# A change to a kernel

A Trainium2 kernel in raw Bass. Each change is traced through the code before it is run; then its result is given, and at the end why.

## The inputs

From the reference program:

~~~python
D_MODEL = 1024
BATCH = 1
SEQ = 256
DEPTH = 1
CHUNK = 64
N_META = 16
HEAD_DIM = 64
Q_BLOCK = 128
POOL_WINDOWS = (2, 4, 8, 16)
N_POOL_GROUPS = 4
POOL_WIDTH = D_MODEL // 4
POOL_GROUP = POOL_WIDTH // N_POOL_GROUPS
FOX_HEADS = (3 * D_MODEL // 8) // HEAD_DIM
FOX_WIDTH = FOX_HEADS * HEAD_DIM
SB_HEADS = (3 * D_MODEL // 8) // HEAD_DIM
SB_WIDTH = SB_HEADS * HEAD_DIM
MIX_WIDTH = POOL_WIDTH + FOX_WIDTH + SB_WIDTH
IN_WIDTH = POOL_WIDTH + 3 * FOX_WIDTH + FOX_HEADS + 3 * SB_WIDTH
IN_SPLITS = (
    POOL_WIDTH,
    POOL_WIDTH + FOX_WIDTH,
    POOL_WIDTH + 2 * FOX_WIDTH,
    POOL_WIDTH + 3 * FOX_WIDTH,
    POOL_WIDTH + 3 * FOX_WIDTH + FOX_HEADS,
    POOL_WIDTH + 3 * FOX_WIDTH + FOX_HEADS + SB_WIDTH,
    POOL_WIDTH + 3 * FOX_WIDTH + FOX_HEADS + 2 * SB_WIDTH,
)
D_FF = ((8 * D_MODEL // 3 + 255) // 256) * 256
EPS = 1e-6
DEPTH_2 = 2
D_FF_2 = 4 * D_MODEL
CONV_CH = D_MODEL // 2
CONV_WIDTH = 31
ATTN_HEAD_DIM = 64
MOBA_BLOCK = 256
def setup_inputs(seed=0):
    out = dict(first_inputs(seed))
    for name, value in second_inputs(seed + 1).items():
        if name != "x":
            out[name + "_2"] = value
    return out
def setup_inputs(seed=0):
    import zlib
    import numpy as np
    out = dict(_drawn_inputs(seed))
    spreads = {}
    factors = {'mix_norm_2': 2.914,
     'ab_ln_g_2': 13.902,
     'ab_ln_b_2': 29.233,
     'c_conv_b_2': 22.279,
     'c_b_r_2': 64.0,
     'c_b_i_2': 28.981,
     'mlp_norm_2': 5.035}
    for name, (base, spread) in spreads.items():
        noise = np.random.default_rng([zlib.crc32(name.encode()), seed]).standard_normal(out[name].shape)
        drawn = base * np.exp(spread * noise) if base else spread * noise
        out[name] = __import__('jax').numpy.asarray(drawn.astype(out[name].dtype))
    for name, factor in factors.items():
        out[name] = (out[name] * factor).astype(out[name].dtype)
    return out
~~~

## The kernel

This version passes the check below. Parts that the changes do not touch are left out, as marked.

~~~python
from contextlib import ExitStack
import concourse.bass as bass
from concourse import mybir
F32 = mybir.dt.float32
F32R = mybir.dt.float32r
ALU = mybir.AluOpType
ACT = mybir.ActivationFunctionType
AX = mybir.AxisListType.X
P = 128
DM = 1024
KC = DM // P
SEQ = 256
NMETA = 16
T1 = NMETA + SEQ
EPS = 1e-6
BIG = 1.0e30
FOX_HEADS = SB_HEADS = 6
HD = 64
QSCALE = HD ** -0.5
POOL_W = 256
FOX_W = FOX_HEADS * HD
MOBA_HEADS = 8
CONV_T = 31
CONV_C = 4
SHIFTS = 4
CONV_Q = 8
CONV_X = SEQ + SHIFTS * (CONV_Q - 1)
# ... lines 28 to 42 left out
IN3 = MLP2 + 2 * FF2
OUT3 = IN3 + 16
MLP3 = OUT3 + KC
NSLABS = MLP3 + 2 * FF2
EARLY = tuple(n + i for n in (IN1, MLP1, IN2, MLP2, IN3, MLP3) for i in range(2)) + (IN2 - 1, IN3 - 1)
EARLY_LO = tuple(n + i for n in (MLP1, IN2, MLP2, IN3, MLP3) for i in (-1, 0)) + (IN1,)
QF, KF, VF, PU, QS, KS, VS = 0, 3, 6, 9, 11, 14, 17
def in1_scale(d):
    return QSCALE if QF <= d < KF or QS <= d < KS else 1.0
def in1_lo(d):
    return NMETA if QF < d < KF or QS <= d < KS else 0
IN1_ORDER = (QF, KF, VF, QF + 1, KF + 1, VF + 1, QF + 2, KF + 2, VF + 2, PU, PU + 1, QS, KS, KS + 1, VS, QS + 1, KS + 2,
             VS + 1, VS + 2, QS + 2)
FOX_READY = 7
ROW1_SLOT = 14
# ... lines 58 to 62 left out
GLU_ORDER = (0, 2, 1, 3)
TAPS_COLUMN, TAPS_SLOT = {6: 2, 7: 2, 8: 2, 9: 2, 10: 2}, (3, 3, 3, 3, 3, 2, 2, 2)
IN2_STEP = {1: 9, 2: 13, 3: 17, 4: 10, 6: 14, 7: 18, 8: 11, 10: 15, 11: 19}
OUT2 = IN2 + 20
PAIR_CHUNK = (0, 1, 2, 7)
CONV_CHUNK = 3
# ... lines 69 to 79 stand in the diff
E_IN2 = E_MLP1 + 2 * FF1
E_MLP2 = E_IN2 + 20
E_IN3 = E_MLP2 + FF2
E_MLP3 = E_IN3 + 16
(ACC_OUT1, ACC_MLP1, ACC_OUT2, ACC_MLP2, ACC_OUT3, ACC_MLP3) = range(6)
(A_NORM1, A_MIX1, A_NORM2, A_MIX0, A_CAT2, A_MLP0, A_MIXC, A_LRU, A_MLPC) = range(9)
(F_MIX1, F_CAT2, F_CONV, F_LRU) = range(4)
# ... lines 87 to 90 left out
PAR = (("norm1", KC), ("norm2", KC), ("final_norm", KC), ("mix_norm_2", 2 * KC), ("mlp_norm_2", 2 * KC),
       ("final_norm_2", KC), ("c_conv_b_2", KC), ("c_b_r_2", KC), ("c_b_i_2", KC), ("c_lambda_2", KC),
       ("pool_scale", 2), ("fox_out_gain", 3), ("sb_out_gain", 3), ("ab_ln_g_2", CONV_C), ("ab_ln_b_2", CONV_C),
       ("c_conv_w_2", LRU_T * KC), ("ab_conv_w_2", CONV_T * CONV_C))
# ... lines 95 to 103 left out
FOX_S, MOBA_S = FOX_HEADS, MOBA_HEADS
FOX_U, MOBA_U = 2 * FOX_S, 2 * MOBA_S
FL_P = HD + FOX_HEADS
FOX_N = (NMETA + P, NMETA + SEQ)
# ... lines 108 to 110 left out
def build(nc, slabs, xT, par_in, fbias_in, poolw_in, gatew_in, convw_in, out):
    with ExitStack() as ctx:
# ... lines 113 to 116 left out
        bank = [ctx.enter_context(nc.psum_tensor(f"bank{i}", [P, 512], F32)) for i in range(8)]
        gemm_bank = bank[0:2]
        acc_bank = bank[2:6]
        stat_bank = bank[6]
        aux_bank = bank[7]
        def half(b, j):
            return b[:, SEQ * (j % 2):SEQ * (j % 2) + SEQ]
        def slot_bank(u):
            return acc_bank[3] if u % 2 else gemm_bank[0]
        def col_bank(i):
            return aux_bank if i == 2 else gemm_bank[i % 2]
        def in1_bank(i):
            return acc_bank[0] if i == 3 else col_bank(i)
# ... lines 130 to 133 left out
        af = sb("af", [P, KC, SEQ])
# ... lines 135 to 137 left out
        gg, half_gb = sb("gg", [P, KC]), sb("half_gb", [P, 2 * CONV_C])
        std = sb("std", [P, T1])
        rstd = sb("rstd", [P, T1])
        r1, ln_r = sb("r1", [P, SEQ]), sb("ln_r", [P, SEQ])
        proj = sb("proj", [P, 20, T1])
        hidhi = sb("hidhi", [P, 4, SEQ], F32R)
        hidlo = sb("hidlo", [P, 4, SEQ], F32R)
# ... lines 145 to 154 left out
        dist = sb("dist", [P, 2, SEQ])
# ... lines 156 to 163 left out
        hidg = ssb[:, :, 0:SEQ]
        hidu = prob[:, 0:2, 0:SEQ]
        probT = sb("probT", [P, 2, 3 * P])
        y = sb("y", [P, KC, SEQ])
        hid, hid2 = y[:, 0:2, :], y[:, 2:4, :]
        zpad = sb("zpad", [P, CONV_C, CONV_X + SHIFTS])
        t8 = sb("t8", [P, KC, SEQ])
        cv = t8[:, 0:CONV_C, :]
        n_convw, n_zsh = CONV_C * 4 * CONV_Q * 32, CONV_C * 4 * CONV_X
        shared = sb("shared", [P, n_convw + n_zsh])
        convw = shared[:, 0:n_convw].rearrange("p (k g q m) -> p k g q m", k=CONV_C, g=4, q=CONV_Q)
        zsh = shared[:, n_convw:n_convw + n_zsh].rearrange("p (k g x) -> p k g x", k=CONV_C, g=4)
# ... lines 176 to 189 left out
        pd = first_only(P, 2, SEQ)
# ... lines 191 to 198 left out
        hi_done, lo_done, slab_used = sem("hi_done"), sem("lo_done"), sem("slab_used")
        gemm_evac, acc_ready, prod_ready = sem("gemm_evac"), sem("acc_ready"), sem("prod_ready")
# ... lines 201 to 206 left out
        af_ready, ahi_ready, alo_ready = sem("af_ready"), sem("ahi_ready"), sem("alo_ready")
        act_hid, hid_hi, hid_lo = sem("act_hid"), sem("hid_hi"), sem("hid_lo")
        fl_x, fl_ln, cum_ready, cum_t = sem("fl_x"), sem("fl_ln"), sem("cum_ready"), sem("cum_t")
        vT, v_ready = sem("vT"), sem("v_ready")
        s_ready, s_biased, m_ready, p_ready = sem("s_ready"), sem("s_biased"), sem("m_ready"), sem("p_ready")
        p_normed, pT, pT_copied, o_ready = sem("p_normed"), sem("pT"), sem("pT_copied"), sem("o_ready")
# ... lines 213 to 222 left out
        z_shifted = [sem(f"z_shifted{i}") for i in range(CONV_C)]
# ... lines 224 to 235 left out
        sb_bank = (aux_bank, gemm_bank[1])
        sum_bank = (aux_bank[:, :].rearrange("p (a b) -> p a b", a=2),
                    gemm_bank[1][:, 0:2 * (SBW - SEQ)].rearrange("p (a b) -> p a b", a=2))
        sbo_bank = (half(gemm_bank[0], 0), half(gemm_bank[0], 1), half(aux_bank, 0))
        sbs_bank = (half(gemm_bank[0], 0), half(gemm_bank[0], 1), half(aux_bank, 1))
# ... lines 241 to 243 left out
        def row_operand(s, k):
            if s == A_LRU and k < 2:
# ... lines 246 to 268 left out
        def _(pool):
# ... lines 270 to 320 left out
            pool.wait_ge(gemm_evac, E_IN1 + 2 + IN1_ORDER.index(PU + 1))
# ... lines 322 to 346 left out
            pool.wait_ge(conv, CONV_C - 1)
# ... lines 348 to 357 left out
            pool.wait_ge(o_ready, FOX_S + MOBA_S)
# ... lines 359 to 362 left out
            for j in range(KC):
                pool.wait_ge(lru_gate, 2 * j + 2)
                pool.tensor_tensor(y[:, j, :], y[:, j, :], af[:, j, :], ALU.mult).then_inc(lru_ix, 1)
# ... lines 366 to 368 left out
        def _(act):
# ... lines 370 to 377 left out
            def split(n, q=0):
                act.wait_ge(raw_loaded[n % R], 16 * (n // R + (1 if n % R >= 2 else 0) + q))
                if n >= R:
                    act.wait_ge(slab_used, n + R * q - R + 1)
                act.activation(whi[:, n % R, :, :], raw[:, n % R, :, :], ACT.Copy).then_inc(hi_done, 1)
            def split_ahead(n, q=0):
                if n not in EARLY and n + LOOKAHEAD < NSLABS:
                    split(n + LOOKAHEAD, q)
# ... lines 386 to 396 left out
            def residual_hi(i, lo=NMETA):
                for k in range(KC):
                    act.wait_ge(h_ready, KC * (i - 1) + k + 1)
                    if i < N_FINAL:
                        g = GAIN[i] + k
                        act.activation(ahi[:, k, lo:], h[:, k, lo:], ACT.Copy, scale=par[:, g:g + 1]).then_inc(ahi_ready, 1)
                        for j in (SQUARES_CHUNKS if i in (N_MIX0, N_MIXC) else SQUARES_ROWS).get(k, ()):
# ... lines 404 to 419 left out
            def operand_hi(s, f, k):
                act.wait_ge(af_ready, KC * f + k + 1)
                act.activation(row_operand(s, k)[0], af[:, k, :], ACT.Copy).then_inc(ahi_ready, 1)
            def values(i, dst, bank):
                act.wait_ge(vT, i + 1)
                act.activation(vtok[:, 0:2, dst:dst + P], bank[:, 0:2 * P].rearrange("p (a b) -> p a b", a=2), ACT.Copy)
                act.activation(vtok[0:NMETA, 2, dst:dst + P], bank[0:NMETA, 2 * P:3 * P], ACT.Copy).then_inc(v_ready, 1)
# ... lines 427 to 437 left out
            def transposed(s, s0, copies):
                act.wait_ge(pT, s + 1)
                if s >= 1:
                    act.wait_ge(o_ready, s0 + s)
                copies(s % 2).then_inc(pT_copied, 1)
            def fox_transposed(s, hd):
                full, m = P * (s % 2 + 1), NMETA
                act.wait_ge(fox_T, 2 * s + hd + 1)
                if s >= 1:
                    act.wait_ge(o_ready, s)
                act.activation(probT[:, hd, 0:full], acc_bank[2][:, 0:full], ACT.Copy)
                act.activation(probT[0:m, hd, full:full + P], acc_bank[2][0:m, full:full + P], ACT.Copy).then_inc(fox_T_copied, 1)
            def moba_copies(t):
                full = P * (t + 1)
                return act.activation(probT[:, :, 0:full], stat_bank[:, :].rearrange("p (a b) -> p a b", a=2)[:, :, 0:full],
                                      ACT.Copy)
            exp_ln_tables()
            act.wait_ge(par_loaded, 16)
            for i in range(PIECES):
                act.wait_ge(x_loaded[i], 16)
                for k in (2 * i, 2 * i + 1):
                    g = GAIN[N_NORM1] + k
                    act.activation(ahi[:, k, :], h[:, k, :], ACT.Copy, scale=par[:, g:g + 1]).then_inc(ahi_ready, 1)
                for b in range(2):
                    act.wait_ge(piece_loaded[b][i], 16)
                    act.activation(whi[:, b, 2 * i:2 * i + 2, :], raw[:, b, 2 * i:2 * i + 2, :], ACT.Copy)\
# ... lines 464 to 471 left out
            for n in range(IN1, IN1 + FOX_READY + 1):
                split_ahead(n)
# ... lines 474 to 483 left out
            act.activation(tri_r[:, :], tri[:, :], ACT.Copy).then_inc(sb_ones, 1)
            act.activation(ones_r[:, :], ones[:, :], ACT.Copy).then_inc(sb_ones, 1)
            values(0, 0, acc_bank[2])
            values(1, P, acc_bank[3])
            for u in range(ROW1_SLOT + KC):
                if u == ROW1_SLOT:
                    act.wait_ge(slab_used, OUT1)
                    operand_hi(A_MIX1, F_MIX1, 0)
                if 1 <= u < ROW1_SLOT:
                    split_ahead(IN1 + FOX_READY + u)
                elif u >= ROW1_SLOT:
                    split_ahead(OUT1 + u - ROW1_SLOT)
                if 2 <= u <= FOX_U + 1:
                    fox_transposed(u // 2 - 1, u % 2)
                if u in SB_COPY:
                    p = SB_COPY[u]
                    act.wait_ge(sbo_ready, p + 1)
                    act.activation(y[:, 5 + p, :], sbo_bank[p], ACT.Copy).then_inc(sbo_copied, 1)
                    act.wait_ge(sbo_copied, p + 1)
                    act.activation(sq[:, 3 + p, NMETA:], y[:, 5 + p, :], ACT.Square).then_inc(sb_sq, 1)
                if u in FOX_COPY:
                    p = FOX_COPY[u]
                    act.wait_ge(o_ready, 2 * p + 2)
                    act.activation(y[:, 2 + p, :], half(stat_bank, p), ACT.Copy).then_inc(o_copied, 1)
                    act.wait_ge(o_copied, p + 1)
                    act.activation(sq[:, p, NMETA:], y[:, 2 + p, :], ACT.Square).then_inc(hsq, 1)
                if u == 4:
                    values(2, 2 * P, aux_bank)
                if u == 12:
                    values(3, FOX_W, acc_bank[0])
                    values(4, FOX_W + P, acc_bank[1])
                if u == 13:
                    values(5, FOX_W + 2 * P, acc_bank[0])
# ... lines 517 to 526 left out
                if u in SB_HI:
# ... lines 528 to 531 left out
                    act.activation(sbhi, sbs, ACT.Copy).then_inc(sb_hi, 1)
# ... lines 533 to 544 left out
                if u >= ROW1_SLOT and u + 1 < ROW1_SLOT + KC:
                    operand_hi(A_MIX1, F_MIX1, u + 1 - ROW1_SLOT)
            residual_hi(N_NORM2)
            split_early(MLP1)
            norm_factor(N_NORM2, stat_bank[:, 0:SEQ])
            def swiglu(f, n, q=0, row=True):
                split_ahead(n, 3 * q)
                act.wait_ge(gemm_evac, E_MLP1 + 2 * f + 1 + 8 * q)
                act.activation(hid[:, f % 2, :], hidg[:, f % 2, :], ACT.Silu).then_inc(act_hid, 1)
                if f == FF1 - 1:
                    split_ahead(n + 1, 3 * q)
                act.wait_ge(prod_ready, f + 1 + 4 * q)
                act.activation(hidhi[:, hid_buf(f, FF1 - 1), :], hid2[:, f % 2, :], ACT.Copy).then_inc(hid_hi, 1)
                if f < FF1 - 1:
                    split_ahead(n + 1, 3 * q)
                if f >= 1 and row:
                    split_ahead(n + 2, 3 * q)
# ... lines 562 to 570 left out
            split_ahead(IN2 - 2)
# ... lines 572 to 578 left out
            for i in range(len(IN2_FIRST)):
                split_ahead(IN2 + i)
                if i in (1, 3, 5, 7):
                    k = GLU_ORDER[i // 2]
                    act.wait_ge(gemm_evac, E_IN2 + i + 1)
                    act.activation(sq[:, k, NMETA:], proj[:, 4 + k, NMETA:], ACT.Sigmoid).then_inc(glu, 1)
            exp_ln_tables()
            act.wait_ge(plain_stat, 1)
            act.wait_ge(rstd_ready, RS0[N_MIX0] + 1)
# ... lines 588 to 602 stand in the diff
                        act.activation(vtok[:, 0:2, P * pair:P * pair + P],
# ... lines 604 to 613 stand in the diff
                    act.activation(cv[:, GLU_ORDER[i], :], half(acc_bank[3], i), ACT.Copy).then_inc(conv, 1)
                if u == LN_MEAN_STEP:
# ... lines 616 to 641 stand in the diff
            def squared_relu(f, n, e0, q=0, row=True):
                split_ahead(n, q)
                act.wait_ge(gemm_evac, e0 + f + 1 + 2 * q)
                if f == 2:
                    act.wait_ge(slab_used, n + 2)
                act.activation(hidhi[:, hid_buf(f, FF2 - 1), :], hid[:, f % 2, :], ACT.Square).then_inc(hid_hi, 1)
                if f >= 2 and row:
                    split_ahead(n + 1, q)
            def squared_relu_mlp(base, e0):
                for f in range(3):
                    squared_relu(f, base + f, e0)
                split_ahead(base + 4)
# ... lines 654 to 659 left out
                split_ahead(base + 2 * FF2 - 2)
            squared_relu_mlp(MLP2, E_MLP2)
            residual_hi(N_MIXC)
            split_early(IN3)
            norm_factor(N_MIXC, stat_bank[:, 0:SEQ])
            def gates(k):
                act.wait_ge(lru_sum, k + 1)
                for g, (dst, name) in enumerate(((sq[:, k, NMETA:], "c_b_r_2"), (y[:, k, :], "c_b_i_2"))):
                    b = COL[name] + k
                    act.activation(dst, half(acc_bank[k % 4], g), ACT.Sigmoid, bias=par[:, b:b + 1]).then_inc(lru_gate, 1)
# ... lines 670 to 673 left out
            def gelus(j0, j1):
                act.wait_ge(gemm_evac, E_IN3 + KC + j1)
                act.activation(proj[:, j0:j1, NMETA:], proj[:, j0:j1, NMETA:], ACT.Gelu_apprx_tanh).then_inc(lru_gelu, j1 - j0)
            for i in range(2 * KC):
                if IN3 + i < OUT3 - 1:
                    split_ahead(IN3 + i)
                if i < KC:
                    w, b = COL["c_conv_w_2"] + KC * (LRU_T - 1) + i, COL["c_conv_b_2"] + i
                    act.wait_ge(gemm_evac, E_IN3 + i + 1)
                    act.activation(af[:, i, :], proj[:, 8 + i, NMETA:], ACT.Identity, scale=par[:, w:w + 1],
                                   bias=par[:, b:b + 1]).then_inc(tap0, 1)
                for k in GATES.get(i, ()):
                    gates(k)
                if i == 10:
                    for j in range(KC):
                        act.activation(proj[:, 8 + j, NMETA:], sq[:, j, NMETA:], ACT.Exp, scale=lam[:, 3, j:j + 1])\
                           .then_inc(lru_exp, 1)
                if i in (11, 12):
                    j = 4 * (i - 11)
                    act.wait_ge(lru_tanh, j + 4)
# ... lines 694 to 703 stand in the diff
                if j >= 1:
                    operand_hi(A_LRU, F_LRU, j)
                split_ahead(OUT3 + j - 1)
                if j == 1:
                    gelus(6, KC)
            split_ahead(MLP3 - 1)
# ... lines 710 to 712 left out
            norm_factor(N_MLPC, stat_bank[:, 0:SEQ])
            squared_relu_mlp(MLP3, E_MLP3)
            residual_hi(N_FINAL)
            for k in range(FINAL_D, KC):
                g = GAIN[N_FINAL] + k
                act.activation(af[:, k, :], h[:, k, NMETA:], ACT.Copy, scale=par[:, g:g + 1]).then_inc(scaled, 1)
            norm_factor(N_FINAL, stat_bank[:, 0:SEQ])
        @block.vector
        def _(dve):
# ... lines 722 to 730 left out
            def split_ahead(n, q=0):
                if n not in EARLY_LO and n + LOOKAHEAD < NSLABS:
                    split(n + LOOKAHEAD, q)
# ... lines 734 to 737 left out
            def operand_lo(s, k):
                dve.wait_ge(ahi_ready, KC * s + k + 1)
                hi, lo = row_operand(s, k)
                dve.tensor_tensor(lo, af[:, k, :], hi.bitcast(F32), ALU.subtract).then_inc(alo_ready, 1)
# ... lines 742 to 746 left out
            def acc_add(m, n, i, s):
                for j in range(KC):
                    if j < KC - 2:
                        dve.wait_ge(acc_ready, 3 * m + j // 2 + 1)
                    else:
                        dve.wait_ge(slab_used, n + 1)
                    dve.tensor_tensor(h[:, j, NMETA:], half(acc_bank[j // 2], j), h[:, j, NMETA:], ALU.add)\
# ... lines 754 to 757 left out
            def take(n, src, d, scale=1.0, lo=NMETA, ahead=True):
                dve.wait_ge(slab_used, n + 1)
                dve.scalar_tensor_tensor(proj[:, d, lo:], src[:, lo:T1], scale, rstd[:, lo:],
                                         ALU.mult, ALU.mult).then_inc(gemm_evac, 1)
                if ahead:
                    split_ahead(n)
# ... lines 764 to 791 left out
            dve.tensor_scalar(half_gb[:, :], par[:, g0:g0 + 2 * CONV_C], 0.5, None, ALU.mult)
# ... lines 793 to 809 left out
            dve.wait_ge(slab_used, IN1 + 1)
            dve.tensor_tensor(lf[:, 4, :], gemm_bank[0][0:FL_P, 0:T1], rstd[0:FL_P, :], ALU.mult).then_inc(gemm_evac, 1)
            dve.wait_ge(gemm_evac, E_IN1 + 1)
            dve.tensor_scalar(lf[:, 0, :], lf[:, 4, :], fbias[:, 0:1], None, ALU.add).then_inc(fl_x, 1)
            split_ahead(IN1)
            for n in range(IN1 + 1, IN1 + FOX_READY + 1):
                d = IN1_ORDER[n - IN1 - 1]
                take(n, in1_bank(n - IN1), d, in1_scale(d), in1_lo(d))
# ... lines 818 to 822 left out
            def fox_bias(s, hd, dst):
                t, n = s % 2, FOX_N[s % 2]
                c = FOX_HEADS * t + 2 * (s // 2) + hd
                return dve.scalar_tensor_tensor(dst, acc_bank[hd][:, 0:n], cumT[:, c:c + 1], fmask[:, t, 0:n],
                                                ALU.add, ALU.add)
            dve.wait_ge(cum_t, 1)
            dve.tensor_scalar(cumT[:, :], aux_bank[:, 0:2 * FOX_HEADS], 1.0, None, ALU.mult).then_inc(cum_t, 1)
            dve.wait_ge(cum_t, 2)
            def head_norm(k):
                g = COL["fox_out_gain"] + k
                dve.scalar_tensor_tensor(af[:, 2 + k, :], y[:, 2 + k, :], par[:, g:g + 1], sq[:, k, NMETA:],
# ... lines 834 to 841 stand in the diff
                    head_norm(FOX_NORM[u])
                if u in SB_NORM:
                    dve.wait_ge(sb_std, SB_NORM[u] + 1)
                    head_norm(3 + SB_NORM[u])
                if u in SB_SCORES:
                    p = SB_SCORES[u]
# ... lines 848 to 859 left out
                if u in SB_SUMS:
                    p = SB_SUMS[u]
                    dve.wait_ge(r_ready, p + 1)
                    for a, c0, c1 in ((0, 0, SEQ), (1, SEQ, SBW)):
# ... lines 864 to 872 left out
                if u == 7:
                    dve.wait_ge(pool_mixed, 1)
                    for c in range(2):
                        g = COL["pool_scale"] + c
                        dve.tensor_scalar(af[:, c, :], half(aux_bank, c), par[:, g:g + 1], None, ALU.mult).then_inc(af_ready, 1)
                if 1 <= u < ROW1_SLOT:
                    d = IN1_ORDER[n - IN1 - 1]
                    take(n, slot_bank(u), d, in1_scale(d), in1_lo(d), ahead=False)
                if u in SB_HI:
# ... lines 882 to 887 stand in the diff
                    dve.wait_ge(hstd, FOX_NORM[u] + 1)
                    head_norm(FOX_NORM[u])
                if u >= ROW1_SLOT and u + 1 < ROW1_SLOT + KC:
                    operand_lo(A_MIX1, u + 1 - ROW1_SLOT)
            acc_add(ACC_OUT1, MLP1 - 1, N_NORM2, A_NORM2)
            split_early(MLP1)
            dve.wait_ge(rstd_ready, RS0[N_NORM2] + 1)
            def swiglu(f, n, q=0, row=True):
                dve.wait_ge(slab_used, n + 1 + 12 * q)
                src = aux_bank if f == 1 else gemm_bank[0]
                dve.tensor_tensor(hidg[:, f % 2, :], src[:, NMETA:T1], rstd[:, NMETA:], ALU.mult).then_inc(gemm_evac, 1)
                split_ahead(n, 3 * q)
                dve.wait_ge(slab_used, n + 2 + 12 * q)
                dve.tensor_tensor(hidu[:, f % 2, :], gemm_bank[1][:, NMETA:T1], rstd[:, NMETA:], ALU.mult).then_inc(gemm_evac, 1)
                dve.wait_ge(gemm_evac, E_MLP1 + 2 * f + 2 + 8 * q)
                dve.wait_ge(act_hid, f + 1 + 4 * q)
                dve.tensor_tensor(hid2[:, f % 2, :], hidu[:, f % 2, :], hid[:, f % 2, :], ALU.mult).then_inc(prod_ready, 1)
                if f == FF1 - 1:
                    split_ahead(n + 1, 3 * q)
# ... lines 907 to 910 left out
                if f < FF1 - 1:
                    split_ahead(n + 1, 3 * q)
                if f >= 1 and row:
                    split_ahead(n + 2, 3 * q)
# ... lines 915 to 923 left out
            split_ahead(IN2 - 2)
# ... lines 925 to 933 left out
            def taps(t0, n):
# ... lines 935 to 937 left out
                for t in range(t0, t0 + n):
                    w = COL["ab_conv_w_2"] + CONV_C * t + k
                    z = zpad[:, k, t:t + SEQ]
# ... lines 941 to 949 left out
            for i, c in enumerate(IN2_FIRST):
                take(IN2 + i, col_bank(i), c, QSCALE if 8 <= c < 12 else 1.0)
                tap = taps(tap, TAPS_COLUMN.get(i, 0))
            def alibi_bias(s, hd, dst):
                t, n = s % 2, MOBA_N[s % 2]
                slope = 2.0 ** (-8.0 * (2 * (s // 2) + hd + 1) / MOBA_HEADS)
                return dve.scalar_tensor_tensor(dst, dist[:, t, 0:n], -slope, gemm_bank[hd][:, 0:n],
                                                ALU.mult, ALU.add)
            n = IN2 + len(IN2_FIRST)
# ... lines 959 to 984 stand in the diff
                for k in FINAL_RESIDUAL.get(u, ()):
                    final_residual(k)
                if u == LN_MEAN_STEP:
                    dve.wait_ge(ln_mean, 1)
                    dve.wait_ge(conv_taps, 1)
                    for k in range(CONV_C):
                        dve.scalar_tensor_tensor(cv[:, k, :], half(acc_bank[3], 0), -1.0 / (CONV_C * P), cv[:, k, :],
# ... lines 992 to 997 stand in the diff
            dve.wait_ge(h_final, KC)
            acc_add(ACC_OUT2, MLP2 - 1, N_MLP0, A_MLP0)
            split_early(MLP2)
            dve.wait_ge(rstd_ready, RS0[N_MLP0] + 1)
            def squared_relu(f, n, e0, m0, q=0, row=True):
                dve.wait_ge(slab_used, n + 1 + 4 * q)
                dve.scalar_tensor_tensor(hid[:, f % 2, :], col_bank(f)[:, NMETA:T1], 0.0, rstd[:, NMETA:],
                                         ALU.max, ALU.mult).then_inc(gemm_evac, 1)
                split_ahead(n, q)
                dve.wait_ge(gemm_evac, e0 + f + 1 + 2 * q)
# ... lines 1008 to 1013 left out
                if f >= 2 and row:
                    split_ahead(n + 1, q)
            def squared_relu_mlp(base, e0, m0):
                for f in range(3):
                    squared_relu(f, base + f, e0, m0)
                split_ahead(base + 4)
# ... lines 1020 to 1025 left out
                split_ahead(base + 2 * FF2 - 2)
# ... lines 1027 to 1034 left out
            acc_add(ACC_MLP2, IN3 - 1, N_MIXC, A_MIXC)
            split_early(IN3)
# ... lines 1037 to 1042 left out
            def recur(j):
                dve.wait_ge(lru_root, j + 1)
                dve.wait_ge(lru_y, j + 1)
                link(dve.tensor_tensor(y[:, j, :], y[:, j, :], sq[:, j, NMETA:], ALU.mult))
                link(dve.tensor_tensor_scan(t8[:, j, :], proj[:, 8 + j, NMETA:], y[:, j, :], 0.0, ALU.mult, ALU.add))
            def gated_output(j):
# ... lines 1049 to 1060 stand in the diff
                if 1 <= i <= KC:
                    k = i - 1
                    dve.wait_ge(tap0, k + 1)
                    for t in range(LRU_T - 1):
                        w = COL["c_conv_w_2"] + KC * t + k
                        x0 = NMETA - LRU_T + 1 + t
                        ins = dve.scalar_tensor_tensor(af[:, k, :], proj[:, 8 + k, x0:x0 + SEQ], par[:, w:w + 1],
                                                       af[:, k, :], ALU.mult, ALU.add)
                        if t < LRU_T - 2:
                            link(ins)
                    ins.then_inc(af_ready, 1)
# ... lines 1072 to 1075 left out
            for j in range(1, KC):
                operand_lo(A_LRU, j)
                if j + 1 < KC:
                    recur(j + 1)
                    gated_output(j + 1)
                split_ahead(OUT3 + j - 2)
            split_ahead(MLP3 - 2)
            split_ahead(MLP3 - 1)
# ... lines 1084 to 1089 left out
            for k in range(FINAL_D):
                g = GAIN[N_FINAL] + k
                ins = dve.tensor_scalar(af[:, k, :], h[:, k, NMETA:], par[:, g:g + 1], None, ALU.mult)
# ... lines 1093 to 1095 left out
            for k in range(0, KC, 2):
                dve.tensor_tensor(y[:, k:k + 2, :], af[:, k:k + 2, :],
                                  rstd[:, NMETA:].rearrange("p (a t) -> p a t", a=1).broadcast_to((P, 2, SEQ)),
                                  ALU.mult).then_inc(fin_ready, 1)
        @block.tensor
        def _(pe):
# ... lines 1102 to 1108 left out
            def column(n, bank, q=0, lo=NMETA):
# ... lines 1110 to 1112 left out
                ins.then_inc(slab_used, 1)
            def first_columns(n, s, lo=NMETA):
# ... lines 1115 to 1128 left out
                for k in range(KC):
                    pe.wait_ge(alo_ready, KC * s + k + 1)
                    for b in range(2):
# ... lines 1132 to 1134 left out
                        if k == KC - 1:
                            ins.then_inc(slab_used, 1)
            def row(n, xh, xl, q=0, first=False, last=False):
                slab_ready(n, q)
                for j in range(KC):
                    ins = three(half(acc_bank[j // 2], j), n, j, xh, xl, start=first and j % 2 == 0, stop=last)
                    if last and j % 2 and j < KC - 1:
                        ins.then_inc(acc_ready, 1)
                ins.then_inc(slab_used, 1)
# ... lines 1144 to 1149 left out
            def last_rows(f, n, m):
                pe.wait_ge(hid_lo, m + 2)
                slab_ready(n + 1)
                for j in range(KC):
                    dst = half(acc_bank[j // 2], j)
# ... lines 1155 to 1158 left out
                ins.then_inc(slab_used, 2)
# ... lines 1160 to 1177 left out
            def values(c, bank):
                for j, m in enumerate(FOX_TILES[1]):
                    ins = pe.transpose(bank[0:m, P * j:P * j + P], proj[:, c, P * j:P * j + m], ident[:, :])
                ins.then_inc(vT, 1)
            def pair_scores(s, s0, qc, kc, k0, keys, banks, extra=None):
                pair, t = s // 2, s % 2
# ... lines 1184 to 1186 left out
                for hd in range(2):
                    b = HD * hd
                    ins = pe.matmul(banks[hd][:, 0:n], proj[b:b + HD, qc + pair, NMETA + P * t:NMETA + P * t + P],
                                    proj[b:b + HD, kc + pair, k0:k0 + n], start=True, stop=not extra)
                if extra:
                    for hd in range(2):
                        ins = extra(pair, hd, banks[hd][:, 0:n], n)
# ... lines 1194 to 1202 left out
            def pair_values(s, tiles, bank):
                pair, t = s // 2, s % 2
                for j, m in enumerate(tiles[t]):
                    for hd in range(2):
                        b = HD * hd
                        ins = pe.matmul(bank[b:b + HD, P * t:P * t + P], vtok[0:m, j, P * pair + b:P * pair + b + HD],
                                        probT[0:m, hd, P * j:P * j + P], start=(j == 0), stop=(j == len(tiles[t]) - 1))
                ins.then_inc(o_ready, 1)
# ... lines 1211 to 1214 left out
            for n in range(IN1 + 2, IN1 + FOX_READY + 1):
                if n > IN1 + 3:
                    pe.wait_ge(gemm_evac, E_IN1 + n - IN1 - (3 if n < IN1 + 6 else 1))
                column(n, in1_bank(n - IN1), lo=in1_lo(IN1_ORDER[n - IN1 - 1]))
# ... lines 1219 to 1221 left out
            pe.wait_ge(gemm_evac, E_IN1 + FOX_READY)
            values(VF, acc_bank[2])
            values(VF + 1, acc_bank[3])
            pe.wait_ge(cum_ready, 1)
            for t in range(2):
                ins = pe.transpose(aux_bank[:, FOX_HEADS * t:FOX_HEADS * t + FOX_HEADS],
# ... lines 1228 to 1230 left out
            def forgetting(pair, hd, dst, n):
                b = HD * hd
                return pe.matmul(dst, nsel[b:b + FOX_HEADS, 2 * pair + hd, :], cum[b:b + FOX_HEADS, 0:n], start=False, stop=True)
            def fox_transposes(s, hd):
# ... lines 1235 to 1237 left out
                for j, m in enumerate(FOX_TILES[s % 2]):
                    ins = pe.transpose(acc_bank[2][0:m, P * j:P * j + P], prob[:, 2 * (s % 2) + hd, P * j:P * j + m], ident[:, :])
                ins.then_inc(fox_T, 1)
            def fox_values(s):
                pair = s // 2
                pe.wait_ge(fox_T_copied, 2 * s + 2)
                if s % 2 == 0:
                    pe.wait_ge(v_ready, pair + 1)
                    if pair >= 1:
                        pe.wait_ge(o_copied, pair)
                elif pair >= 1:
                    pe.wait_ge(hstd, pair)
                pair_values(s, FOX_TILES, half(stat_bank, pair))
            def sb_scores(p):
                if p == 0:
                    pe.wait_ge(af_ready, KC * F_MIX1 + 2)
# ... lines 1254 to 1281 left out
            def sb_values(p):
# ... lines 1283 to 1285 left out
                for j in range(3):
                    m = P if j < 2 else NMETA
                    for hd in range(2):
                        b = HD * hd
                        ins = pe.matmul(sbo_bank[p][b:b + HD, SBQ[j]:SEQ], vtok[0:m, j, FOX_W + P * p + b:FOX_W + P * p + b + HD],
# ... lines 1291 to 1293 left out
            for u in range(ROW1_SLOT + KC):
                s = u // 2
                if u % 2 == 0 and s < FOX_S:
                    if s == 0:
                        pe.wait_ge(cum_ready, 1)
                    pair_scores(s, 0, QF, KF, 0, FOX_N, acc_bank[0:2], forgetting)
                if u % 2 == 0 and 2 <= s < FOX_S + 2:
                    fox_values(s - 2)
                if 1 <= s <= FOX_S:
                    fox_transposes(s - 1, u % 2)
                if u == 4:
                    pe.wait_ge(cum_t, 2)
                    pe.wait_ge(gemm_evac, E_IN1 + 2 + IN1_ORDER.index(VF + 2))
                    values(VF + 2, aux_bank)
                if u == 7:
                    pe.wait_ge(pool_d, 2)
                    pe.wait_ge(small_loaded, 32)
                    pe.wait_ge(v_ready, 3)
                    for g in range(4):
                        b, c = HD * (g % 2), g // 2
                        ins = pe.matmul(aux_bank[b:b + HD, SEQ * c:SEQ * c + SEQ], poolw[b:b + HD, c, :],
                                        pd[b:b + HD, c, :], start=True, stop=True)
                    ins.then_inc(pool_mixed, 1)
                if u == 12:
                    pe.wait_ge(s_biased, FOX_U)
# ... lines 1319 to 1334 stand in the diff
                    pe.matmul(half(stat_bank, p), block64[:, :], sq[:, p, NMETA:], start=True, stop=True).then_inc(hstat, 1)
                if u in SB_STAT:
                    p = SB_STAT[u]
                    pe.wait_ge(sb_sq, p + 1)
                    if p >= 1:
                        pe.wait_ge(sb_std, p)
                    pe.matmul(sbs_bank[p], block64[:, :], sq[:, 3 + p, NMETA:], start=True, stop=True).then_inc(sb_stat, 1)
                if u in SB_SCORES:
                    p = SB_SCORES[u]
                    pe.wait_ge(gemm_evac, E_IN1 + 2 + IN1_ORDER.index((KS + 1, KS + 2, QS + 2)[p]))
# ... lines 1345 to 1347 left out
                if 1 <= u < ROW1_SLOT:
                    n = IN1 + FOX_READY + u
                    if u == 1:
                        pe.wait_ge(v_ready, 2)
                    pe.wait_ge(gemm_evac, E_IN1 + n - IN1 - 1)
                    column(n, slot_bank(u), lo=in1_lo(IN1_ORDER[n - IN1 - 1]))
                if u >= ROW1_SLOT:
                    if u == ROW1_SLOT:
                        pe.wait_ge(v_ready, 6)
                        pe.wait_ge(gemm_evac, E_IN1 + 21)
                    operand_row(OUT1, A_MIX1, u - ROW1_SLOT)
            def gate_up(f, n, q=0):
                if f > 1:
                    pe.wait_ge(gemm_evac, E_MLP1 + 2 * f - 1 + 8 * q)
                column(n, aux_bank if f == 1 else gemm_bank[0], 3 * q)
                pe.wait_ge(gemm_evac, E_MLP1 + 2 * f + 8 * q)
# ... lines 1364 to 1382 left out
            for i in range(2, len(IN2_FIRST)):
                if i > 2:
                    pe.wait_ge(gemm_evac, E_IN2 + i - 1)
                column(IN2 + i, col_bank(i))
# ... lines 1387 to 1389 left out
            def moba_bank(pair):
                pe.wait_ge(v_ready, 7 + pair)
                if pair >= 1:
                    pe.wait_ge(af_ready, KC * F_CAT2 + pair)
            def conv_half(i, part):
                k = GLU_ORDER[i]
                if part == 0:
                    pe.wait_ge(convw_loaded, 16 * CONV_C)
# ... lines 1398 to 1400 left out
                for q in range(part * CONV_Q // 2, (part + 1) * CONV_Q // 2):
                    for g in range(4):
                        ins = pe.matmul(half(acc_bank[3], i)[32 * g:32 * g + 32, :], convw[:, k, g, q, :],
                                        zsh[:, k, g, SHIFTS * q:SHIFTS * q + SEQ], start=(q == 0), stop=(q == CONV_Q - 1),
# ... lines 1405 to 1407 left out
            for u in range(MOBA_U + 3):
# ... lines 1409 to 1411 left out
                if new_pair:
                    pe.wait_ge(gemm_evac, taken - (1 if u else 0))
                s = u // 2
                if u % 2 == 0:
                    if s < MOBA_S:
                        pair_scores(s, FOX_S, 8, 12, NMETA, MOBA_N, gemm_bank)
                    if s == 1:
                        pe.wait_ge(rstd_ready, RS0[N_MIX0] + 2)
                    if 1 <= s <= MOBA_S:
                        pair_transposes(s - 1, FOX_S, MOBA_TILES, lambda hd, j: stat_bank[:, SEQ * hd + P * j:SEQ * hd + P * j + P])
                elif 1 <= s <= MOBA_S:
# ... lines 1423 to 1425 left out
                    pair_values(s - 1, MOBA_TILES, aux_bank)
                if new_pair:
                    pe.wait_ge(gemm_evac, taken)
                    for g in range(2):
                        ins = pe.transpose(acc_bank[2][:, P * g:P * g + P],
                                           proj[:, 16 + u // 4, NMETA + P * g:NMETA + P * g + P], ident[:, :])
                    ins.then_inc(vT, 1)
                if u in IN2_STEP:
                    pe.wait_ge(gemm_evac, taken - 1)
                    column(n, acc_bank[n % 2])
                    n, taken = n + 1, taken + 1
                if u in OUT2_STEP:
                    if OUT2_STEP[u] == 0:
                        pe.wait_ge(v_ready, 10)
                        pe.wait_ge(ln_std, 1)
                    operand_row(OUT2, A_CAT2, OUT2_STEP[u])
                    n += 1
                if 1 <= u < 2 * CONV_C - 2:
                    conv_half(u // 2 + 1, u % 2)
                if u == LN_MEAN_STEP:
                    pe.wait_ge(ln_sum, 1)
                    pe.matmul(half(acc_bank[3], 0), ones[:, :], sq[:, 4, NMETA:], start=True, stop=True).then_inc(ln_mean, 1)
                if u == LN_VAR_STEP:
                    pe.wait_ge(ln_sum, 2)
                    pe.matmul(half(acc_bank[3], 1), ones[:, :], sq[:, 6, NMETA:], start=True, stop=True).then_inc(ln_var, 1)
            for i in range(max(OUT2_STEP.values()) + 1, KC):
                operand_row(OUT2, A_CAT2, i)
            def squared_relu_mlp(base, e0, m0, s, i):
                first_columns(base, s)
                stats(i)
                column(base + 2, col_bank(2))
                hidden_row(0, base + 3, m0, first=True)
                hidden_row(1, base + 4, m0 + 1)
                def column_and_row(f, n, q=0):
                    pe.wait_ge(gemm_evac, q * 2 + (e0 + f - 1))
# ... lines 1461 to 1466 left out
                for f in (FF2 - 2, FF2 - 1):
                    pe.wait_ge(gemm_evac, e0 + f - 1)
# ... lines 1469 to 1472 left out
            first_columns(IN3, A_MIXC)
            stats(N_MIXC)
            for i in range(2, 2 * KC):
                if i > 2:
                    pe.wait_ge(gemm_evac, E_IN3 + i - 1)
                column(IN3 + i, col_bank(i))
                for k in GATES.get(i, ()):
                    if k == 0:
                        pe.wait_ge(gatew_loaded, 32)
                    pe.wait_ge(af_ready, KC * F_CONV + k + 1)
                    if k >= 4:
                        pe.wait_ge(lru_gate, 2 * (k - 3))
                    for g in range(2):
                        ins = pe.matmul(half(acc_bank[k % 4], g), gatew[:, g, k, :], af[:, k, :], start=True, stop=True)
                    ins.then_inc(lru_sum, 1)
            pe.wait_ge(lru_gate, 2 * KC)
            for i in range(KC):
                operand_row(OUT3, A_LRU, i)
            squared_relu_mlp(MLP3, E_MLP3, FF1 + FF2, A_MLPC, N_MLPC)
            stats(N_FINAL)
def lay_out(a, np):
# ... lines 1494 to 1513 left out
    s += [column(w_in, starts[d]) for d in IN1_ORDER]
    s += rows(a["w_out"][0])
    s += behind(list(zip(columns(a["w_gate"][0], range(FF1)), columns(a["w_up"][0], range(FF1)))), rows(a["w_down"][0]))
    s += columns(a["ab_w_in_2"][0], IN2_FIRST + tuple(IN2_STEP.values()))
# ... lines 1518 to 1530 left out
    convw = np.zeros((SHIFTS, 32, CONV_C, 4, CONV_Q, 32), np.float32)
# ... lines 1532 to 1554 left out
~~~

## The check

Each version is built for the chip and then run in the instruction-level simulator with its race detector on. The run must end, and the outputs must be finite and agree with the reference within bounds. A version can fail by a data race, a semaphore race, a deadlock, NaN or inf, wrong values, a read of memory that it has not written, or a refusal by the build. The simulator fills memory that was never written with NaN and refuses most reads of bytes that still belong to an earlier tile.

## Change 1, to the kernel above

~~~diff
--- before.py
+++ after.py
@@ -69,11 +69,13 @@
 CAT2_STEP = {12: 0, 13: 1, 15: 2, 16: 3, 17: 4}
 OUT2_STEP = {13: 0, 14: 1, 16: 2, 17: 3, 18: 4}
 OUT2_ORDER = (4, 5, 6, 0, 1, 2, 3, 7)
-LN_MEAN_STEP, LN_VAR_STEP, LN_NORM_STEP, SILU_STEP = 9, 11, 13, 15
+PAIR_STEP = {6: 0, 10: 1, 14: 2}
+LN_MEAN_STEP, LN_VAR_STEP, LN_NORM_STEP, SILU_STEP = 9, 11, 13, {15: (0, 1), 17: (2, 3)}
 PLAIN_COLUMN = 4
-FINAL_RESIDUAL, RESIDUAL_ROW = {11: (0, 1)}, {5: (2, 3), 6: (4, 5), 7: (6, 7)}
+FINAL_RESIDUAL, RESIDUAL_ROW = {18: (0, 1)}, {5: (2, 3), 6: (4, 5), 7: (6, 7)}
+DVE_SPLITS = {13: (-1,), 14: (0, 1), 16: (2,), 17: (3,), 18: (4,)}
 SQUARES_ROWS, SQUARES_CHUNKS = {1: (0,), 3: (2,), 7: (4, 6)}, {1: (0,), 3: (2,), 5: (4,), 7: (6,)}
-GATES = {3: (0,), 4: (1, 2)} | {k + 2: (k,) for k in range(3, KC)}
+GATES = {k + 3: (k,) for k in range(6)} | {9: (6, 7)}
 IN3_ORDER = tuple(range(8, 16)) + tuple(range(8))
 E_IN1 = 0
 E_MLP1 = E_IN1 + 21
@@ -588,15 +590,17 @@
             inverse_root(r1[:, :], std[:, NMETA:], half(stat_bank, 1), DM).then_inc(rstd_ready, 1)
             n = IN2 + len(IN2_FIRST)
             for u in range(MOBA_U + 3):
-                if u in IN2_STEP or u in OUT2_STEP:
+                slab = u in IN2_STEP or u in OUT2_STEP
+                if slab and u % 2 and u < max(IN2_STEP) + 1:
                     split_ahead(n)
                     n += 1
-                if u == max(IN2_STEP) + 1:
-                    act.wait_ge(slab_used, OUT2)
-                    operand_hi(A_CAT2, F_CAT2, CAT2_STEP[u])
                 if u % 2 == 0:
                     if 1 <= u // 2 <= MOBA_S:
                         transposed(u // 2 - 1, FOX_S, moba_copies)
+                    if u in PAIR_STEP:
+                        pair = PAIR_STEP[u]
+                        act.wait_ge(o_ready, FOX_S + 2 * pair + 2)
+                        act.activation(af[:, PAIR_CHUNK[pair], :], aux_bank[:, 0:SEQ], ACT.Copy).then_inc(af_ready, 1)
                     if u % 4 == 0 and u < MOBA_U:
                         pair = u // 4
                         act.wait_ge(vT, 7 + pair)
@@ -604,10 +608,11 @@
                                        acc_bank[2][:, 0:2 * P].rearrange("p (g d) -> p g d", g=2), ACT.Copy).then_inc(v_ready, 1)
                     if u // 2 < MOBA_S:
                         probabilities(u // 2, FOX_S, MOBA_N)
-                if u >= 6 and u % 4 == 2:
-                    pair = u // 4 - 1
-                    act.wait_ge(o_ready, FOX_S + 2 * pair + 2)
-                    act.activation(af[:, PAIR_CHUNK[pair], :], aux_bank[:, 0:SEQ], ACT.Copy).then_inc(af_ready, 1)
+                if u in CAT2_STEP and u > max(IN2_STEP) + 1:
+                    operand_hi(A_CAT2, F_CAT2, CAT2_STEP[u])
+                if slab and (u % 2 == 0 or u > max(IN2_STEP)):
+                    split_ahead(n)
+                    n += 1
                 if u in (1, 3, 5):
                     i = u // 2 + 1
                     act.wait_ge(conv_summed, i)
@@ -616,26 +621,33 @@
                     for k in range(CONV_C):
                         act.wait_ge(ln_dev, k + 1)
                         act.activation(sq[:, k, NMETA:], cv[:, k, :], ACT.Square).then_inc(ln_sq, 1)
+                if u == max(IN2_STEP):
+                    act.wait_ge(slab_used, OUT2)
+                    operand_hi(A_CAT2, F_CAT2, 0)
                 if u == LN_VAR_STEP:
                     act.wait_ge(ln_var, 1)
                     inverse_root(ln_r[:, :], std[:, NMETA:], half(acc_bank[3], 1), CONV_C * P).then_inc(ln_std, 1)
                 if u == LN_NORM_STEP:
                     exp_tanh_tables()
-                    for k in range(CONV_C):
+                if u in SILU_STEP:
+                    for k in SILU_STEP[u]:
                         act.wait_ge(ln_norm, k + 1)
                         act.activation(sq[:, k, NMETA:], cv[:, k, :], ACT.Tanh, scale=half_gb[:, k:k + 1],
                                        bias=half_gb[:, CONV_C + k:CONV_C + k + 1])
                         act.activation(af[:, CONV_CHUNK + k, :], cv[:, k, :], ACT.Identity, scale=half_gb[:, k:k + 1],
                                        bias=half_gb[:, CONV_C + k:CONV_C + k + 1]).then_inc(ln_half, 1)
-                if u in CAT2_STEP and u > max(IN2_STEP) + 1:
-                    operand_hi(A_CAT2, F_CAT2, CAT2_STEP[u])
             for i in range(max(CAT2_STEP.values()) + 1, KC):
+                if i == KC - 1:
+                    act.wait_ge(o_ready, FOX_S + MOBA_S)
+                    act.activation(af[:, PAIR_CHUNK[3], :], aux_bank[:, 0:SEQ], ACT.Copy).then_inc(af_ready, 1)
                 operand_hi(A_CAT2, F_CAT2, i)
-                split_ahead(OUT2 + i)
+            split_ahead(OUT2 + KC - 3)
+            split_ahead(OUT2 + KC - 2)
             exp_ln_tables()
             link(act.activation(lam[:, 0, :], par[:, COL["c_lambda_2"]:COL["c_lambda_2"] + KC], ACT.Abs))
             link(act.activation(lam[:, 1, :], lam[:, 0, :], ACT.Exp, scale=-1.0))
             act.activation(lam[:, 2, :], lam[:, 1, :], ACT.Ln, bias=1.0).then_inc(lam_ln, 1)
+            split_ahead(OUT2 + KC - 1)
             residual_hi(N_MLP0)
             split_early(MLP2)
             norm_factor(N_MLP0, stat_bank[:, 0:SEQ])
@@ -694,10 +706,10 @@
                     act.wait_ge(lru_exp, j + 4)
                     act.activation(sq[:, j:j + 4, NMETA:], t8[:, j:j + 4, :], ACT.Sqrt, scale=-1.0)\
                        .then_inc(lru_root, 4)
-                if i == 14:
-                    operand_hi(A_LRU, F_LRU, 0)
                 if i in (13, 14):
                     gelus(3 * (i - 13), 3 * (i - 12))
+                if i == 13:
+                    operand_hi(A_LRU, F_LRU, 0)
             for j in range(KC):
                 if j == 2:
                     act.wait_ge(slab_used, OUT3)
@@ -834,8 +846,6 @@
                                          ALU.mult, ALU.mult).then_inc(af_ready, 1)
             for u in range(ROW1_SLOT + KC):
                 n = IN1 + FOX_READY + u
-                if u == ROW1_SLOT:
-                    operand_lo(A_MIX1, 0)
                 softmax_slot(u, FOX_S, 0, FOX_N, fox_bias)
                 if u in FOX_NORM and u > ROW1_SLOT:
                     dve.wait_ge(hstd, FOX_NORM[u] + 1)
@@ -882,6 +892,8 @@
                     p = SB_HI[u]
                     dve.wait_ge(sb_hi, p + 1)
                     dve.tensor_tensor(sblo, sbs, sbhi.bitcast(F32), ALU.subtract).then_inc(sb_lo, 1)
+                if u == ROW1_SLOT - 1:
+                    operand_lo(A_MIX1, 0)
                 if u >= 1:
                     split_ahead(n)
                 if u in FOX_NORM and u < ROW1_SLOT:
@@ -959,26 +971,31 @@
             for u in range(MOBA_U + 3):
                 if u == max(IN2_STEP) + 1:
                     operand_lo(A_CAT2, CAT2_STEP[u])
-                    split_ahead(OUT2 - 1)
                 softmax_slot(u, MOBA_S, FOX_S, MOBA_N, alibi_bias)
-                if u == LN_NORM_STEP:
+                if u in CAT2_STEP and u > max(IN2_STEP) + 1:
+                    operand_lo(A_CAT2, CAT2_STEP[u])
+                if u == LN_NORM_STEP - 1:
                     dve.wait_ge(ln_std, 1)
                     for k in range(CONV_C):
                         dve.tensor_tensor(cv[:, k, :], cv[:, k, :], ln_r[:, :], ALU.mult).then_inc(ln_norm, 1)
                 if u in IN2_STEP:
                     c = IN2_STEP[u]
-                    take(n, acc_bank[n % 2], c, QSCALE if 8 <= c < 12 else 1.0, ahead=n < OUT2 - 1)
+                    take(n, acc_bank[n % 2], c, QSCALE if 8 <= c < 12 else 1.0, ahead=u < 8)
                     n += 1
+                    if u > 8 and n < OUT2:
+                        split_ahead(n - 1)
+                if u == 9:
+                    split_ahead(n - 1)
                 if u in OUT2_STEP:
-                    split_ahead(n)
                     n += 1
-                if u in CAT2_STEP and u > max(IN2_STEP) + 1:
-                    operand_lo(A_CAT2, CAT2_STEP[u])
+                if u >= max(IN2_STEP) + 2:
+                    for m in DVE_SPLITS.get(u, ()):
+                        split_ahead(OUT2 + m)
                 if u < len(TAPS_SLOT):
                     tap = taps(tap, TAPS_SLOT[u])
-                if u == SILU_STEP:
+                if u in SILU_STEP:
                     dve.wait_ge(af_ready, KC * F_CAT2 + 3)
-                    for k in range(CONV_C):
+                    for k in SILU_STEP[u]:
                         dve.wait_ge(ln_half, k + 1)
                         c = af[:, CONV_CHUNK + k, :]
                         dve.scalar_tensor_tensor(c, sq[:, k, NMETA:], 1.0, c, ALU.add, ALU.mult).then_inc(af_ready, 1)
@@ -992,6 +1009,7 @@
                                                  ALU.mult, ALU.add).then_inc(ln_dev, 1)
             for i in range(max(CAT2_STEP.values()) + 1, KC):
                 operand_lo(A_CAT2, i)
+            for i in range(max(CAT2_STEP.values()) + 1, KC):
                 split_ahead(OUT2 + i)
                 for k in RESIDUAL_ROW[i]:
                     final_residual(k)
@@ -1049,12 +1067,12 @@
                 dve.wait_ge(lru_gelu, j + 1)
                 dve.tensor_tensor(af[:, j, :], t8[:, j, :], proj[:, j, NMETA:], ALU.mult).then_inc(af_ready, 1)
             for i, c in enumerate(IN3_ORDER):
-                if i >= 14:
-                    gated_output(i - 14)
-                take(IN3 + i, col_bank(i), c, ahead=IN3 + i < OUT3 - 1 and i not in (10, 14))
-                if i == 14:
+                if i == 15:
+                    gated_output(1)
+                take(IN3 + i, col_bank(i), c, ahead=IN3 + i < OUT3 - 1 and i != 10)
+                if i == 13:
+                    gated_output(0)
                     operand_lo(A_LRU, 0)
-                    split_ahead(IN3 + i)
                 if i == 10:
                     decay_steps(range(4))
                     split_ahead(IN3 + i)
@@ -1319,16 +1337,16 @@
                     pe.wait_ge(gemm_evac, E_IN1 + 2 + IN1_ORDER.index(VS + 1))
                     values(VS, acc_bank[0])
                     values(VS + 1, acc_bank[1])
-                if u == 13:
-                    pe.wait_ge(v_ready, 4)
-                    pe.wait_ge(gemm_evac, E_IN1 + 2 + IN1_ORDER.index(VS + 2))
-                    values(VS + 2, acc_bank[0])
                 if u in SB_VALUES:
                     if SB_VALUES[u] == 0:
                         pe.wait_ge(v_ready, 4)
                     if SB_VALUES[u] == 1:
                         pe.wait_ge(v_ready, 6)
                     sb_values(SB_VALUES[u])
+                if u == 13:
+                    pe.wait_ge(v_ready, 4)
+                    pe.wait_ge(gemm_evac, E_IN1 + 2 + IN1_ORDER.index(VS + 2))
+                    values(VS + 2, acc_bank[0])
                 if u in FOX_STAT:
                     p = FOX_STAT[u]
                     pe.wait_ge(hsq, p + 1)
~~~

### Trace

1. The diff in order.
 - Constants: PAIR_STEP is new, SILU_STEP becomes a dict, FINAL_RESIDUAL moves from step 11 to 18, DVE_SPLITS is new, GATES is respaced.
 - ACT MOBA loop: slab splits, pair copies and CAT2 high parts are reordered. Touches aux_bank, af, af_ready, ahi_ready, slab_used.
 - ACT layer norm: Tanh/Identity split over u=15 and 17. The pair 3 copy goes to the tail.
 - ACT LRU: operand_hi(A_LRU, 0) moves from i=14 to 13, after gelus.
 - DVE: operand_lo(A_MIX1, 0) moves from the top of u=14 to late u=13.
 - DVE MOBA: operand_lo earlier, ln_norm at u=12, splits rescheduled, tail low parts grouped.
 - DVE IN3: gated_output(0) after take 13, gated_output(1) before take 15.
 - PE: sb_values before values(VS + 2) at u=13.

2. GATES. New: {3:0, 4:1, 5:2, 6:3, 7:4, 8:5, 9:(6,7)}, so each k occurs once. PE at i=9 for k=7 uses acc_bank[3] and waits lru_gate 8, which gates(3) on ACT at i=6 supplies. af_ready for k=7 comes from DVE at i=8. ACT Exp at i=10 still follows gates(7). No cycle.

3. ACT split count. n starts at IN2+11. Odd steps 1, 3, 7, 11 split at the top; 2, 4, 6, 8, 10 split late. This gives nine slabs, ending at OUT2-1. Steps 13, 14, 16, 17, 18 give OUT2 to OUT2+4, and the tail gives +5, +6, +7. No slab is skipped or repeated.

4. DVE split count. u=1,2,3,4,6,7 take IN2+11..16 with ahead. u=8 takes IN2+17 without a split, and u=9 splits n-1 = IN2+17. u=10 takes IN2+18, n becomes IN2+19, and the split is of IN2+18. u=11 brings n to OUT2, so there is no split; DVE_SPLITS[13] supplies OUT2-1. Then 14:(0,1), 16:2, 17:3, 18:4, tail 5..7. Complete.

5. Can a delayed split starve PE? R and LOOKAHEAD are left out. With equal depth 3, OUT2-1 feeds OUT2+2, which PE needs at u=16, and DVE issues it at u=13. With depth 2 it feeds OUT2+1, needed at u=14, still after DVE u=13. In the other direction, the DVE u=14 split may wait for slab OUT2+1 to be used: PE row 1 needs alo part 1, made by DVE at u=13. Both directions run forward.

6. af_ready counting for F_CAT2. ACT pair copies at u=6, 10, 14 give 1, 2, 3. Can a conv increment mix in early? DVE first waits `KC * F_CAT2 + 3`, then adds 4, 5 at u=15 and 6, 7 at u=17. Can pair 3 precede those? It stands in the tail at i=7, after operand_hi(6), which waits for count 7. The increments are therefore ordered. operand_hi(3) at u=16 needs 4 and operand_hi(4) at u=17 needs 5, both from DVE u=15.

7. aux_bank. At u=6 ACT waits o_ready FOX_S+2, met by PE pair_values at u=3 and 5; `moba_bank(1)` at u=7 waits for the first copy. Pair 3 is written at u=15 and 17 behind af_ready 3. ACT reads it behind FOX_S+8, the last values increment. No printed later column uses aux_bank before A_MLP0 columns, whose operands follow the residual chain.

8. ACT u=11: `slab_used, OUT2` now comes before the ln_var wait. PE u=11 issues column IN2+19 before the ln_var matmul. That column needs gemm_evac taken-1 (DVE u=10) and pT_copied from ACT u=10, both earlier. operand_hi(0) then has af_ready 1 from u=6. It overwrites the high operand only after all IN2 columns finished.

9. Layer norm. DVE u=12 waits ln_std, which ACT makes at u=11; its chain passes through ACT's squares and ln_var, so cv is no longer being read. At u=15 DVE waits ln_half 1 and 2 after operand_lo(2), whose high part ACT wrote earlier in u=15. ACT Tanh at u=15 needs ln_norm 1 and 2, from DVE u=12. u=17 is alike: operand_hi(4) precedes its Tanh, and operand_lo(4) precedes DVE's wait. sq[:, 2:4] has no printed reader between.

10. OUT2 rows start at PE u=13 in all four acc banks. acc_bank[3] is protected by ln_std, acc_bank[2] by v_ready 10, and acc_bank[0:2] by the `taken` wait at u=12. Unchanged by the move.

11. FINAL_RESIDUAL at u=18 then tail 2..7 preserves ascending order, and acc_add still waits `h_final, KC`. The body of final_residual is left out; the move makes its writes to h later.

12. operand_lo(A_MIX1, 0) at DVE u=13 waits for ACT's u=14 operand_hi, which waits slab_used OUT1 = IN1+21, PE column IN1+20 at u=13. That column waits gemm_evac 19, from the take at u=11. values(VS + 2) waits 2+18 = 20, from u=12. DVE still owes only its own split of IN1+20 and possibly a head_norm; no printed ACT wait through the top of u=14 asks for either. No cycle appears.

13. PE u=13. If SB_VALUES holds 13, the entry is 0 or 1; the table is left out. Entry 1 would wait v_ready 6, which needs values(VS + 2), now behind it: a hang. Column IN1+19 at u=12 occupies gemm_bank[0], so sb_values(0), writing the same bank, cannot come before 13, and index 0 is the plausible one there. Its wait v_ready 4 is supplied by ACT u=12, so it does not block.

14. The moved block carried the wait gemm_evac 20, the take at u=12 reading gemm_bank[0]. sbo_bank[0] is half 0 of that bank, so is the take still ahead of the matmul? The PSUM page of the Trainium skill says a TensorE write against a VectorE read of one bank and quadrant collides. The waits in sb_values stand in lines 1283 to 1285, left out; the u=13 fox_transposes waits are also left out. Nothing printed proves the order, and nothing printed shows it missing. This stays open.

15. IN3. ACT i=13: gelus(0,3) waits E_IN3+11, and operand_hi waits for gated_output(0). DVE i=13 waits lru_gelu 1, then the high part. PE does not hold either up, and gated_output(1) at 15 is as before. Does recur(0) come before gated_output(0)? The reads of t8 need the scan. Its first calls lie in lines 1072 to 1075, left out; placed at i=12 or earlier it holds, at i=13 it would read t8 too early. The root for j=0..3 is issued by ACT at i=11, so a call at i=12 is possible.

16. Weighing. The counts, the af_ready order and the MOBA waits close on printed lines. The open places are the gemm_bank[0] order in step 14 and recur(0) in step 15, both resting on unseen lines. The riskiest visible access is the late pair 3 copy, closed by operand_hi(6) and `o_ready, FOX_S + MOBA_S`. The forecast is a pass, with a PSUM race as the main alternative.

Verdict before the run: it passes the check (chance of passing: 66 in 100).

### Result

The version failed with a data race.

~~~text
PsumBankConflict: PSUM bank conflict (core 0): DVE READ(bank0) and the earlier PE WRITE(bank0) both use PSUM bank 0, partitions 0-31, and nothing orders them: the earlier instruction is PE instruction #625 and engine DVE is only synchronized with PE instructions through #619.
Prior Instruction I-3897 :  PE Matmult out=[dt.float32@bank0_set+112:[[512, 64], [1, 144]]] in=[dt.float32@shared_set+5344:[[8640, 128], [1, 144]], dt.float32@vtok_set+1152:[[2304, 128], [1, 64]]] start_tensor_calc=False stop_tensor_calc=False tile_size=(128, 64) tile_position=(0, 0) 
Current Instruction I-1880 : DVE TensorScalarPtr wait:S[slab_used]>=20 out=[dt.float32@proj_set+5168:[[5440, 128], [1, 272]]] in=[dt.float32@bank0_set:[[512, 128], [1, 272]], 1, dt.float32@rstd_set:[[272, 128], [1, 272]]] op0=AluOpType.mult reverse0=False op1=AluOpType.mult reverse1=False apply_transpose=False is_tensor_scalar_addr=False is_scalar_tensor_tensor=True is_tensor_tensor_scan=False negate_second_output=False  update:S[gemm_evac]++1
~~~

## Trying a fix

Step 14: the write is sb_values(0), j=1, hd=0, at bank0+112; the unordered reader is the u=12 take of VS+2 (proj 19*272, slab_used 20), whose gemm_evac increment reaches 20. Putting that wait before sb_values(0) restores the order and keeps the new PE sequence.

~~~diff
--- before.py
+++ after.py
@@ -1341,4 +1341,5 @@
                     if SB_VALUES[u] == 0:
                         pe.wait_ge(v_ready, 4)
+                        pe.wait_ge(gemm_evac, E_IN1 + 2 + IN1_ORDER.index(VS + 2))
                     if SB_VALUES[u] == 1:
                         pe.wait_ge(v_ready, 6)
~~~

The wait for 20 puts every write of sb_values(0) behind the take that reads gemm_bank[0]. The base kernel made the same wait at the same PE step, and DVE reaches that take without PE u=13, so no cycle is expected. The remaining risk is a second fault that the stop hid: the early operand_lo(A_MIX1, 0), the regrouped splits, or recur(0) before gated_output(0). Chance of passing: 82 in 100.

The patched version passed the check.

The run confirms that `sb_values(0)` is now ordered behind the u=12 take, without a cycle; it was not run on a chip. The patch cures the fault. It keeps the new order of `sb_values` and `values(VS + 2)` and gives up only starting that matmul ahead of the take, which was never safe. The same wait inside the block at `u == 13` now adds nothing. The printed lines show no other place to mend.

## Why change 1 failed

Before the change, the wait for `gemm_evac` 20 stood ahead of `sb_values` in the same PE step, as part of the block for `values(VS + 2)`; once it moved, the printed PE waits reached only 19. By the PSUM page of the Trainium skill, a TensorE write and a VectorE read of one bank and quadrant at the same time collide, and the read mostly returns wrong data; an earlier write also spoils the columns not yet taken.

The trace in hindsight. Step 14 reached the exact pair and then let it go: "Nothing printed proves the order, and nothing printed shows it missing." It assumed that some other wait might replace the moved one, and step 16 forecast a pass. The printed lines leaned the other way. The reorder has effect only if 13 is in `SB_VALUES`, for which step 13 had already found index 0 plausible. The other printed `gemm_evac` waits up to that point stop at 19 (`VS + 1` at u=12), and the column at u=13, which also asks for 19, stands after `sb_values`. `v_ready` 4 is raised by ACT and says nothing of the u=12 take. The removal of the one printed guard should have outweighed an unproven substitute.

The recounts in steps 2 to 4, 6 and 12 hold. Step 8 has a harmless slip: `taken` can be at most E_IN2+11 at u=0, or the wait there would hang, so `taken - 1` at u=11 is at most E_IN2+18, which the take at u=8 supplies, not the one at u=10. Step 13's hang for entry 1 was conditional and did not occur. Step 15's open question concerns lines that the patched version keeps, and it passes.

To carry over. When a block with a wait moves behind another PSUM write on the same PE queue, work out which evacuation that wait's number stands for, and check whether the overtaking matmul writes the evacuated bank; an order that lasts only through the moved wait is lost.
